# A change to a kernel

A Trainium2 kernel in Tile for eight cores. Each change is traced through the code before it is run; then its result is given, and at the end why.

## The inputs

From the reference program:

~~~python
D_MODEL = 1024
BATCH = 1
SEQ = 256
DEPTH = 2
HEAD_DIM = D_MODEL // 8
DILATED_CONFIGS = ((128, 1), (512, 4), (2048, 16))
N_GROUPS = len(DILATED_CONFIGS)
N_SLOT_HEADS = 4
N_ATTN_HEADS = N_GROUPS * N_SLOT_HEADS
QKV_WIDTH = 3 * N_ATTN_HEADS * HEAD_DIM
ATTN_WIDTH = N_SLOT_HEADS * HEAD_DIM
N_MEM = 256
N_MEM_HEADS = 4
MEM_WIDTH = N_MEM_HEADS * HEAD_DIM
N_FOURIER_GROUPS = 4
FOURIER_GROUP_DIM = HEAD_DIM
FOURIER_WIDTH = N_FOURIER_GROUPS * FOURIER_GROUP_DIM
MIX_WIDTH = ATTN_WIDTH + MEM_WIDTH
D_FF = ((8 * D_MODEL // 3 + 255) // 256) * 256
N_EXPERTS = 8
TOP_K = 2
D_FF_EXPERT = 7 * D_MODEL // 2
ALPHA = (2.0 * DEPTH) ** 0.25
BETA = (8.0 * DEPTH) ** -0.25
LN_EPS = 1e-5
NEG_INF = -1e30
N_EVEN = (DEPTH + 1) // 2
N_ODD = DEPTH // 2
kernel_name = "hybrid_dilated_fourier_memory_moe_encoder"
~~~

The reference program's inputs, by name, type and shape, before any split over the cores:

~~~text
x: bfloat16 [1, 256, 1024]
mem: bfloat16 [1, 256, 1024]
a_w_in: bfloat16 [1, 1024, 5120]
a_w_mem_kv: bfloat16 [1, 1024, 1024]
a_w_out: bfloat16 [1, 1024, 1024]
a_ln1_g: bfloat16 [1, 1024]
a_ln1_b: bfloat16 [1, 1024]
a_ffn_gate: bfloat16 [1, 1024, 2816]
a_ffn_up: bfloat16 [1, 1024, 2816]
a_ffn_down: bfloat16 [1, 2816, 1024]
a_ln2_g: bfloat16 [1, 1024]
a_ln2_b: bfloat16 [1, 1024]
b_w_in: bfloat16 [1, 1024, 1024]
b_fourier_g: bfloat16 [1, 4, 128]
b_w_mem_kv: bfloat16 [1, 1024, 1024]
b_w_out: bfloat16 [1, 1024, 1024]
b_ln1_g: bfloat16 [1, 1024]
b_ln1_b: bfloat16 [1, 1024]
b_router_w: bfloat16 [1, 1024, 8]
b_router_b: bfloat16 [1, 8]
b_moe_gate: bfloat16 [1, 8, 1024, 3584]
b_moe_up: bfloat16 [1, 8, 1024, 3584]
b_moe_down: bfloat16 [1, 8, 3584, 1024]
b_ln2_g: bfloat16 [1, 1024]
b_ln2_b: bfloat16 [1, 1024]
~~~

## The kernel

This version passes the check below. Parts that the changes do not touch are left out, as marked.

~~~python
import numpy as np
import concourse.bass as bass
from concourse import mybir
F32 = mybir.dt.float32
BF = mybir.dt.bfloat16
I32 = mybir.dt.int32
ALU = mybir.AluOpType
AF = mybir.ActivationFunctionType
AX = mybir.AxisListType
GROUPS = [list(range(8))]
ALL = ("core_a", "core_b", "hbm")
ALPHA = float(4.0 ** 0.25)
EPS = 1e-5
BIG = 1e34
def input_shard_spec():
    return {
        "a_ffn_gate": (None, None, ALL),
        "a_ffn_up": (None, None, ALL),
        "a_ffn_down": (None, ALL, None),
        "b_moe_gate": (None, ALL, None, None),
        "b_moe_up": (None, ALL, None, None),
        "b_moe_down": (None, ALL, None, None),
    }
def _bf16(a):
    import ml_dtypes
    return np.ascontiguousarray(a).astype(ml_dtypes.bfloat16)
def _constants():
    p = np.arange(128)
    ident = np.eye(128, dtype=np.float32)
    u = np.zeros((128, 2, 257), np.float32)
    for t in range(2):
        u[:, t, :256] = (t * 128 + p)[:, None] < np.arange(256)[None, :]
        u[:, t, 256] = 1.0
    iota_f = np.broadcast_to(np.arange(256, dtype=np.float32), (128, 256))
    ang = 2 * np.pi * np.outer(p, p) / 128
    cd = np.cos(ang) / np.sqrt(128.0)
    nsd = -np.sin(ang) / np.sqrt(128.0)
    common = np.concatenate([ident, u.reshape(128, 514), iota_f, cd, nsd], axis=1)
    dil = ((64, 1), (64, 4), (64, 16))
    q = np.arange(256)
    core_b = np.zeros((8, 128, 1024), np.float32)
    core_f = np.zeros((8, 128, 152), np.float32)
    slopes = np.exp2(-(np.arange(1, 13, dtype=np.float32) * np.float32(8.0 / 12)))
    for c in range(8):
        if c < 6:
            g, a = c // 2, c % 2
            side, d = dil[g]
            diff = q[None, :] - q[:, None]
            ok = (diff % d == 0) & (np.abs(diff) <= side * d)
            dm = np.where(ok, np.abs(diff), BIG)
            for h in range(2):
                sl = -slopes[g * 4 + 2 * a + h]
                hi = np.float32(_bf16(np.array([sl]))[0])
                core_f[c, :, h] = hi
                core_f[c, :, 20 + h] = sl - hi
            rel = [a, 2 + a, 4 + a]
        else:
            dm = np.zeros((256, 256))
            rel = [c]
        core_b[c, :, 0:512] = dm.reshape(2, 128, 256).transpose(1, 0, 2).reshape(128, 512)
        half = c // 4
        s = np.arange(256)
        sp = half * 128 + p
        ang = 2 * np.pi * np.outer(s, sp) / 256
        cs = np.concatenate([np.cos(ang), np.sin(ang)], axis=1) / 16.0
        core_b[c, :, 512:1024] = cs.reshape(2, 128, 256).transpose(1, 0, 2).reshape(128, 512)
        core_f[c, :, 2:10] = -1e30
        for r in rel:
            core_f[c, :, 2 + r] = 0.0
        core_f[c, 0:8, 10:18] = np.eye(8)
        core_f[c, c, 18] = 1.0
        core_f[c, :, 22] = p
        core_f[c, :, 23] = p + 128
        core_f[c, :, 24:152] = ident * ALPHA
    dist = np.concatenate([_bf16(core_b[:, :, 0:512]), core_f.view(_bf16(ident).dtype)], axis=2)
    return _bf16(common), np.ascontiguousarray(dist), _bf16(core_b[:, :, 512:1024])
def kernel(tc, ins, outs):
    nc = tc.nc
    common_np, dist_np, dft_np = _constants()
    cst_common = nc.inline_tensor(common_np, name="cst_common")
    cst_dist = nc.inline_tensor(dist_np, name="cst_dist")
    cst_dft = nc.inline_tensor(dft_np, name="cst_dft")
    V, A, P, S, G = nc.vector, nc.scalar, nc.tensor, nc.sync, nc.gpsimd
    from contextlib import ExitStack
    with ExitStack() as es:
        ET = mybir.EngineType
        es.enter_context(tc.manual_schedule(engines={ET.SP, ET.Activation, ET.PE, ET.DVE}))
        keep = es.enter_context(tc.sbuf_pool(name="keep", bufs=1))
        psp = es.enter_context(tc.psum_pool(name="psp", bufs=4))
        def pbig(dt=F32):
            return psp.tile([128, 512 if dt == F32 else 1024], dt, tag="big", name="pbig")
        def ph(dt=F32):
            return psp.tile([128, 512 if dt == F32 else 1024], dt, tag="h", name="ph", bufs=3)
        warm_bank = [psp.tile([128, 512], F32, tag="w", name="warm", bufs=1)]
        zb = keep.tile([128, 512], BF, name="zb")
        V.memset(zb[:], 0.0)
        def warm(n):
            for _ in range(n):
                P.matmul(warm_bank[0][:], lhsT=zb[:, 0:128], rhs=zb[:], start=True, stop=True)
        cmn = keep.tile([128, 1154], BF, name="cmn")
        cb = keep.tile([128, 512 + 304], BF, name="cb")
        cft = keep.tile([128, 512], BF, name="cft")
        cf = cb[:, 512:816].bitcast(F32)
        ident = cmn[:, 0:128]
        cd = cmn[:, 898:1026]
        nsd = cmn[:, 1026:1154]
        iota_f = cmn[:, 642:898]
        alphaI = cf[:, 24:152]
        BLK, XO = 24576, 6 * 24576 + 16384
        arena = es.enter_context(tc.sbuf_pool(name="arena", bufs=1))
        cur = {}
        def at(region, shape, dt, name):
            n = int(np.prod(shape[1:])) * (2 if dt == BF else 4)
            o = cur.get(region, region)
            cur[region] = o + (n + 31) // 32 * 32
            return arena.tile(shape, dt, name=name, offset=o)
        wg = [arena.tile([128, 8, 512], BF, name=f"wg{j}", offset=j * BLK) for j in range(4)]
        wu = [arena.tile([128, 8, 512], BF, name=f"wu{j}", offset=j * BLK + 8192) for j in range(4)]
        wd = [arena.tile([128, 4, 1024], BF, name=f"wd{j}", offset=j * BLK + 16384) for j in range(4)]
        R4, R5, R6, RX = 4 * BLK, 5 * BLK, 6 * BLK, XO + 8192
        xr = at(R4, [128, 2, 1024], BF, "xr")
        mr = at(R4, [128, 2, 1024], BF, "mr")
# ... lines 123 to 132 left out
        S.dma_start(out=xr[:, 0, :], in_=xin[:, 0, :])
        S.dma_start(out=cmn[:, 0:128], in_=cst_common[:, 0:128])
        S.dma_start(out=xr[:, 1, :], in_=xin[:, 1, :])
        S.dma_start(out=mr[:], in_=ins["mem"][0].rearrange("(t p) d -> p t d", p=128))
# ... lines 137 to 142 left out
        gb = keep.tile([128, 72], F32, name="gb")
        ones = keep.tile([128, 128], F32, name="ones")
        xres = keep.tile([128, 8, 32], F32, name="xres")
        k2T = keep.tile([128, 256], BF, name="k2T")
        v2 = keep.tile([128, 2, 128], BF, name="v2")
        w2in = at(XO, [128, 8, 256], BF, "w2in")
        w2out = at(XO, [128, 2, 1024], BF, "w2out")
        rw = keep.tile([128, 8, 8], BF, name="rw")
        rwf = keep.tile([128, 8, 8], F32, name="rwf")
        src = keep.tile([128, 8, 8, 32], BF, name="src")
        recv = keep.tile([128, 8, 256], BF, name="recv")
        every = keep.tile([128, 8, 256], BF, name="every")
        lgx = keep.tile([8, 8, 32], F32, name="lgx")
        lgs = keep.tile([8, 32], F32, name="lgs")
        lgc = keep.tile([8, 1], F32, name="lgc")
        pay = keep.tile([128, 256], BF, name="pay")
        zt = keep.tile([128, 8, 32], F32, name="zt")
        sq = keep.tile([128, 8, 32], F32, name="sq")
        st = keep.tile([128, 64], F32, name="st")
        ms = keep.tile([128, 64], F32, name="ms")
        tm = keep.tile([128, 64], F32, name="tm")
        onesb = keep.tile([128, 128], BF, name="onesb")
        epsc = keep.tile([128, 1], F32, name="epsc")
        SYNC = mybir.DependencyInfo(mybir.DependencyClass.Sync, mybir.DependencyReason.DATA)
        queue = []
        def pump(us, after):
            while queue and us > 0.3:
                us -= queue[0][0]
                for d in queue.pop(0)[1]():
                    if after is not None:
                        tc.add_manual_dep(d.ins, after.ins.name, SYNC, reason="pace")
        def rsqrt(o, i):
            A.activation(out=o, in_=i, func=AF.Ln, bias=epsc[:, 0:1], scale=1.0)
            return A.activation(out=o, in_=o, func=AF.Exp, scale=-0.5)
        def table(silu):
            A.preload_act_table_set("silu_and_others" if silu else "natural_log_exp_and_others")
        table(False)
        def copy(eng, o, i):
            return A.activation(out=o, in_=i, func=AF.Copy) if eng is A else V.tensor_copy(o, i)
        def a2a():
            with tc.collective(replica_groups=GROUPS, shared_outs=[recv[:]], sems=1) as cc:
                (sem,) = cc.sems
                inc = cc.remote_dma_broadcast_einops(
                    recv[:], src[:].rearrange("p s b t -> p s (b t)"), remote_sem=sem,
                    rearrange="R p S f -> S p R f")
                cc.wait_inc(sem, inc, acquire=[recv[:]])
        def ag(dst, s, pat="R p f -> S p R f"):
            with tc.collective(replica_groups=GROUPS, shared_outs=[dst], sems=1) as cc:
                (sem,) = cc.sems
                inc = cc.remote_dma_broadcast_einops(dst, s, remote_sem=sem, repeat=pat)
                cc.wait_inc(sem, inc, acquire=[dst])
        def agx(extra=False):
            dst = every[:].rearrange("p b (r t) -> p b r t", r=8)
            with tc.collective(replica_groups=GROUPS, shared_outs=[every[:], lgx[:]] if extra else [every[:]],
                               sems=2 if extra else 1) as cc:
                if extra:
                    inc2 = cc.remote_dma_broadcast_einops(lgx[:], lgs[:], remote_sem=cc.sems[1],
                                                          repeat="R p f -> S p R f")
                inc = cc.remote_dma_broadcast_einops(dst, pay[:].rearrange("p (b t) -> p b t", b=8),
                                                     remote_sem=cc.sems[0], repeat="R p b t -> S p b R t")
                if extra:
                    cc.wait_inc(cc.sems[1], inc2, acquire=[lgx[:]])
                cc.wait_inc(cc.sems[0], inc, acquire=[every[:]])
        xflat = xres[:].rearrange("p b t -> p (b t)")
        def residual():
            ps = pbig()
            P.matmul(ps[:, 0:256], lhsT=alphaI, rhs=xflat, start=True, stop=False, skip_group_check=True)
            return ps
        def layernorm(ps, gi, bi, n=(0, 0, 0), router=False, last=False):
            for r in range(8):
                P.matmul(ps[:, 0:256], lhsT=ident, rhs=recv[:, r, :], start=False, stop=r == 7, skip_group_check=True)
            z = ps[:, 0:256].rearrange("p (b t) -> p b t", b=8)
            bt = lambda ap: ap.rearrange("p b t -> p t b")
            A.activation(out=sq[:].rearrange("p b t -> p (b t)"), in_=ps[:, 0:256], func=AF.Square)
            i = V.tensor_reduce(out=st[:, 0:32], in_=bt(z), axis=AX.X, op=ALU.add)
            pump(n[0], i)
            pm, pe = ph(), ph()
            P.matmul(pm[:, 0:32], lhsT=ones[:], rhs=st[:, 0:32], start=True, stop=True)
            i = V.tensor_reduce(out=st[:, 32:64], in_=bt(sq[:]), axis=AX.X, op=ALU.add)
            pump(n[1], i)
            warm(1)
            P.matmul(pe[:, 0:32], lhsT=ones[:], rhs=st[:, 32:64], start=True, stop=True)
            i = V.tensor_copy(ms[:, 0:32], pm[:, 0:32])
            pump(n[2], i)
            V.tensor_tensor(out=tm[:, 0:32], in0=ms[:, 0:32], in1=ms[:, 0:32], op=ALU.mult)
            V.tensor_tensor(out=tm[:, 32:64], in0=pe[:, 0:32], in1=tm[:, 0:32], op=ALU.subtract)
            rsqrt(tm[:, 0:32], tm[:, 32:64])
            bc = lambda ap: ap.unsqueeze(1).to_broadcast([128, 8, 32])
            bg = lambda ap: ap.unsqueeze(2).to_broadcast([128, 8, 32])
            V.tensor_tensor(out=zt[:], in0=z, in1=bc(ms[:, 0:32]), op=ALU.subtract)
            V.tensor_tensor(out=sq[:], in0=zt[:], in1=bg(gb[:, gi * 8:gi * 8 + 8]), op=ALU.mult)
            if router:
                psm = ph()
                for b in range(8):
                    P.matmul(psm[0:8, 32:64], lhsT=rwf[:, b, :], rhs=sq[:, b, :], start=b == 0, stop=b == 7)
                V.tensor_tensor(out=lgs[:], in0=psm[0:8, 32:64], in1=tm[0:8, 0:32], op=ALU.mult)
                V.tensor_scalar(out=lgs[:], in0=lgs[:], scalar1=lgc[:, 0:1], scalar2=None, op0=ALU.add)
            V.tensor_tensor(out=zt[:], in0=sq[:], in1=bc(tm[:, 0:32]), op=ALU.mult)
            i = V.tensor_tensor(out=pay[:].rearrange("p (b t) -> p b t", b=8), in0=zt[:],
                                in1=bg(gb[:, bi * 8:bi * 8 + 8]), op=ALU.add)
            if not last:
                V.tensor_tensor(out=xres[:], in0=zt[:], in1=bg(gb[:, bi * 8:bi * 8 + 8]), op=ALU.add)
            return i
        def evac_y(j, ps):
            return copy(V if j % 2 == 0 else A, src[:, :, 2 * j:2 * j + 2, :].rearrange("p s b t -> p b s t"),
                        ps[:].rearrange("p (b s t) -> p b s t", b=2, s=8))
        win = ins["a_w_in"][0].rearrange("(c p) f -> p c f", p=128)
        wmk = ins["a_w_mem_kv"][0].rearrange("(c p) f -> p c f", p=128)
        own = lambda t, lo, hi: t[bass.ds(pid, 1), :, lo:hi].rearrange("o p f -> (o p) f")
        def either(t, a, b, between):
            i1 = S.dma_start(out=t, in_=a, cond=pid < 6, bounds_check="skip_entire_dma")
            between()
            i2 = S.dma_start(out=t, in_=b, cond=pid >= 6, bounds_check="skip_entire_dma")
            tc.declare_no_dep(i2.ins, i1.ins, reason="only one of the two runs")
            return i1
        def reads(mm, load):
            tc.add_manual_dep(mm.ins, load.ins.name, SYNC, reason="either load")
        S.dma_start(out=wq[:], in_=win[:, :, bass.ds(pid * 256 + ismem * 3072, 256)])
        wk_a = either(wk[:], win[:, :, bass.ds(pid * 256 + 1536, 256)], wmk[:, :, bass.ds(par * 256, 256)],
                      lambda: S.dma_start(out=cb[:], in_=own(cst_dist, 0, 816)))
        wv_a = either(wv[:], win[:, :, bass.ds(pid * 256 + 3072, 256)], wmk[:, :, bass.ds(par * 256 + 512, 256)],
                      lambda: S.dma_start(out=wo[:], in_=ins["a_w_out"][
                          0, bass.ds(par * 256 + ismem * 512, 256), :].rearrange("(c p) d -> p c d", p=128)))
        V.memset(ones[:], 1.0 / 1024.0)
        V.memset(onesb[:], 1.0)
        V.memset(epsc[:], EPS)
        mg = ins["b_moe_gate"][0, 0].rearrange("(c p) f -> p c f", p=128)
        mu = ins["b_moe_up"][0, 0].rearrange("(c p) f -> p c f", p=128)
        md = ins["b_moe_down"][0, 0].rearrange("(c p) d -> p c d", p=128)
        wkv = ins["b_w_mem_kv"][0].rearrange("(c p) f -> p c f", p=128)
        w2i = ins["b_w_in"][0].rearrange("(c p) f -> p c f", p=128)
        def dma(out, in_, us):
            return us, lambda: [S.dma_start(out=out, in_=in_)]
        def pair(t, w, i):
            return [dma(t[:, c:c + 4, i * 128:(i + 1) * 128], w[:, c:c + 4, bass.ds(grp * 128 + i * 512, 128)], 0.75)
                    for c in (0, 4)]
        def halves(t, w):
            return [dma(t[:, c:c + 4, :], w[:, c:c + 4, :], 1.1) for c in (0, 4)]
        for i, k in enumerate(("a_ln1_g", "a_ln1_b", "a_ln2_g", "a_ln2_b", "b_ln1_g", "b_ln1_b", "b_ln2_g",
                               "b_ln2_b")):
            G.dma_start(out=gr[i * 8:(i + 1) * 8, :], in_=ins[k][0].rearrange("(b p) -> b p", p=128))
        G.dma_start(out=gr[64:65, 0:8], in_=ins["b_router_b"][:, :])
        G.dma_start(out=gr[65:66, :], in_=ins["b_fourier_g"][0, bass.ds(grp, 1), :])
        queue += halves(fg, ins["a_ffn_gate"][0].rearrange("(c p) f -> p c f", p=128))
        queue += halves(fu, ins["a_ffn_up"][0].rearrange("(c p) f -> p c f", p=128))
        queue += [dma(fd[:, i, :], ins["a_ffn_down"][0, i * 128:i * 128 + 128, :], 0.8) for i in range(2)]
        queue += [dma(fd[0:96, 2, :], ins["a_ffn_down"][0, 256:352, :], 0.6)] + pair(w2kv, wkv, 0) + pair(w2kv, wkv, 1)
        queue += [dma(cmn[:, 128:1154], cst_common[:, 128:1154], 0.8), dma(cft[:], own(cst_dft, 0, 512), 0.4)]
        queue += pair(w2in, w2i, 0) + pair(w2in, w2i, 1)
        queue += [dma(w2out[:, i, :], ins["b_w_out"][0, bass.ds(grp * 128 + i * 512, 128), :], 0.8) for i in range(2)]
        queue += [dma(rw[:], ins["b_router_w"][0].rearrange("(c p) e -> p c e", p=128), 0.45)]
        def block(j):
            q = []
            for t, w in ((wg, mg), (wu, mu)):
                for c in range(0, 8, 2):
                    q.append((0.8, lambda t=t, w=w, c=c: dma(t[j][:, c:c + 2, :], w[:, c:c + 2, j * 512:(j + 1) * 512], 0)[1]()))
            if j < 6:
                for i in range(4):
                    q.append((0.8, lambda i=i: dma(wd[j][:, i, :], md[:, j * 4 + i, :], 0)[1]()))
            return q
        for j in range(4):
            queue += block(j)
        pump(4.0, None)
        warm(8)
        xmT = at(R5, [128, 2, 8, 256], BF, "xmT")
        def transposed(i, r):
            for t in range(2):
                for k in range(2):
                    pt = pbig(BF)
                    for c in range(4):
                        P.transpose(pt[:, c * 128:(c + 1) * 128],
                                    r[:, t, (4 * k + c) * 128:(4 * k + c + 1) * 128], ident)
                    copy(A if k else V, xmT[:, i, 4 * k:4 * k + 4, t * 128:(t + 1) * 128],
                         pt[:, 0:512].rearrange("p (c f) -> p c f", c=4))
        transposed(0, xr)
        warm(2)
        transposed(1, mr)
        qT = at(R5, [128, 2, 256], BF, "qT")
        kT = at(R5, [128, 2, 256], BF, "kT")
        vv = at(R5, [128, 2, 256], BF, "vv")
        dg = at(R6, [128, 2, 2, 128], BF, "dg")
        pq = ph()
        for h in range(2):
            for c in range(8):
                P.matmul(pq[:, h * 256:(h + 1) * 256], lhsT=wq[:, c, h * 128:(h + 1) * 128],
                         rhs=xmT[:, 0, c, :], start=c == 0, stop=c == 7)
        A.activation(out=qT[:].rearrange("p h f -> p (h f)"), in_=pq[:], func=AF.Copy, scale=float(128 ** -0.5))
        for h in range(2):
            for i, c in ((0, h), (1, 20 + h)):
                V.tensor_scalar(out=dg[:, h, i, :], in0=ident, scalar1=cf[:, c:c + 1], scalar2=None, op0=ALU.mult)
        xkv = lambda c, lo, n: xmT[:, bass.ds(ismem, 1), c, lo:lo + n].rearrange("p o f -> p (o f)")
        for h in range(2):
            pk = ph()
# ... lines 336 to 348 left out
        for t in range(2):
# ... lines 350 to 356 left out
            for h in range(2):
                k = t * 2 + h
                last = A.activation(out=pr[:, t, h, :], in_=sc[t][:, h * 256:(h + 1) * 256], func=AF.Exp,
                                    bias=nm[:, k:k + 1], scale=1.0, accum_out=ml[:, 4 + k:5 + k])
        V.tensor_copy(xres[:], xmT[:, 0, :, bass.ds(pid * 32, 32)])
        pv = ph()
        for t in range(2):
            for c in range(8):
                reads(P.matmul(pv[:, t * 256:(t + 1) * 256], lhsT=xkv(c, t * 128, 128), rhs=wv[:, c, :],
                               start=c == 0, stop=c == 7), wv_a)
        copy(A, vv[:].rearrange("p t f -> p (t f)"), pv[:])
        mlx = at(R6, [128, 8, 8], F32, "mlx")
        pump(2.5, last)
        ag(mlx[:], ml[:])
        prT = at(R5, [128, 2, 2, 2, 128], BF, "prT")
        for t in range(2):
            pt = ph(BF)
            for h in range(2):
                for kc in range(2):
                    o = (h * 2 + kc) * 128
                    P.transpose(pt[:, o:o + 128], pr[:, t, h, kc * 128:(kc + 1) * 128], ident)
            copy(V, prT[:, t].rearrange("p h k q -> p (h k q)"), pt[:, 0:512])
        po = pbig()
        for t in range(2):
# ... lines 381 to 385 left out
        pt = ph(BF)
# ... lines 387 to 390 left out
        V.tensor_tensor(out=mm[:], in0=mlx[:, :, 0:4], in1=cf[:, 2:10].unsqueeze(2).to_broadcast([128, 8, 4]),
                        op=ALU.add)
        mx = at(R6, [128, 4], F32, "mx")
        V.tensor_reduce(out=mx[:], in_=mm[:].rearrange("p r k -> p k r"), axis=AX.X, op=ALU.max)
        ee = at(R6, [128, 9, 4], F32, "ee")
        V.tensor_tensor(out=ee[:, 0:8, :], in0=mm[:], in1=mx[:].unsqueeze(1).to_broadcast([128, 8, 4]),
                        op=ALU.subtract)
        V.tensor_tensor(out=ee[:, 8, :], in0=ml[:, 0:4], in1=mx[:], op=ALU.subtract)
        A.activation(out=ee[:].rearrange("p r k -> p (r k)"), in_=ee[:].rearrange("p r k -> p (r k)"), func=AF.Exp)
        V.tensor_tensor(out=mm[:], in0=ee[:, 0:8, :], in1=mlx[:, :, 4:8], op=ALU.mult)
        V.tensor_reduce(out=mx[:], in_=mm[:].rearrange("p r k -> p k r"), axis=AX.X, op=ALU.add)
        V.reciprocal(mx[:], mx[:])
        hw = at(R6, [128, 4], F32, "hw")
        last = V.tensor_tensor(out=hw[:], in0=ee[:, 8, :], in1=mx[:], op=ALU.mult)
        pump(2.2, last)
        ob = at(R5, [128, 4, 128], BF, "ob")
        pt = ph(BF)
        for t in range(2):
            V.tensor_tensor(out=ob[:, 2 * t:2 * t + 2, :], in0=po[:, t * 256:(t + 1) * 256].rearrange("p (h d) -> p h d", h=2),
                            in1=hw[:, 2 * t:2 * t + 2].unsqueeze(2).to_broadcast([128, 2, 128]), op=ALU.mult)
            for h in range(2):
                o = h * 256 + t * 128
                P.transpose(pt[:, o:o + 128], ob[:, t * 2 + h, :], ident)
        oT = at(R6, [128, 2, 256], BF, "oT")
        copy(V, oT[:].rearrange("p h q -> p (h q)"), pt[:, 0:512])
        warm(1)
        for j in range(4):
            py = pbig()
            for i in range(2):
                for h in range(2):
                    b = 2 * j + i
                    P.matmul(py[:, i * 256:(i + 1) * 256], lhsT=wo[:, h, b * 128:(b + 1) * 128], rhs=oT[:, h, :],
                             start=h == 0, stop=h == 1)
            last = evac_y(j, py)
        pump(3.2, last)
        a2a()
        ps = residual()
        warm(6)
        last = layernorm(ps, 0, 1, n=(1.6, 0.8, 0.8))
        table(True)
        pump(3.2, last)
        agx()
        warm(12)
        hs = at(RX, [128, 3, 256], F32, "hs")
        ha = at(RX, [128, 3, 256], BF, "ha")
        for f in range(3):
            m = 128 if f < 2 else 96
            pg = ph()
            for w, o in ((fg, 0), (fu, 256)):
                for c in range(8):
                    P.matmul(pg[0:m, o:o + 256], lhsT=w[:, c, f * 128:f * 128 + m],
                             rhs=every[:, c, :], start=c == 0, stop=c == 7)
            last = A.activation(out=hs[0:m, f, :], in_=pg[0:m, 0:256], func=AF.Silu)
            pump((3.2, 2.4, 1.6)[f], last)
            V.tensor_tensor(out=ha[0:m, f, :], in0=hs[0:m, f, :], in1=pg[0:m, 256:512], op=ALU.mult)
        pys = [pbig() for _ in range(4)]
        for part in ((0, 1), (2,)):
            for j in range(4):
                for i in range(2):
                    for f in part:
                        m = 128 if f < 2 else 96
                        b = 2 * j + i
                        P.matmul(pys[j][:, i * 256:(i + 1) * 256], lhsT=fd[0:m, f, b * 128:(b + 1) * 128],
                                 rhs=ha[0:m, f, :], start=f == 0 and i == 0, stop=f == 2, skip_group_check=True)
                if part == (2,):
                    last = evac_y(j, pys[j])
        table(False)
        pump(3.2, last)
        a2a()
        pk = ph()
        for c in range(8):
            P.matmul(pk[:, 0:256], lhsT=w2kv[:, c, 0:128], rhs=xmT[:, 1, c, :], start=c == 0, stop=c == 7)
        copy(A, k2T[:], pk[:, 0:256])
        pv = ph()
        for t in range(2):
            for c in range(8):
                P.matmul(pv[:, t * 128:(t + 1) * 128], lhsT=xmT[:, 1, c, t * 128:(t + 1) * 128],
                         rhs=w2kv[:, c, 128:256], start=c == 0, stop=c == 7)
        copy(A, v2[:].rearrange("p t f -> p (t f)"), pv[:, 0:256])
        V.tensor_copy(rwf[:], rw[:])
        ps = residual()
        pc = ph()
        for b in range(8):
            P.matmul(pc[0:8, 0:1], lhsT=rwf[:, b, :], rhs=gb[:, 40 + b:41 + b], start=b == 0, stop=b == 7)
        V.tensor_tensor(out=lgc[:], in0=pc[0:8, 0:1], in1=gb[0:8, 64:65], op=ALU.add)
        last = layernorm(ps, 2, 3, n=(1.6, 0.8, 0.8))
        pump(3.2, last)
        agx()
        V.memset(src[:], 0.0)
        ps = residual()
        warm(10)
        cur[RX] = RX
        cur.pop(XO)
        for j in (4, 5, 6):
            wg.append(arena.tile([128, 8, 512], BF, name=f"wg{j}", offset=j * BLK))
            wu.append(arena.tile([128, 8, 512], BF, name=f"wu{j}", offset=j * BLK + 8192))
            if j < 6:
                wd.append(arena.tile([128, 4, 1024], BF, name=f"wd{j}", offset=j * BLK + 16384))
            queue += block(j)
        pq, pu0, ps2, pu1 = ph(), ph(), ph(), pbig()
        pu = (pu0, pu1)
        def proj_u(t):
            for c in range(8):
                P.matmul(pu[t][:, 0:128], lhsT=every[:, c, t * 128:(t + 1) * 128], rhs=w2in[:, c, 0:128],
                         start=c == 0, stop=c == 7)
# ... lines 496 to 499 left out
        last = A.activation(out=q2T[:], in_=pq[:, 0:128], func=AF.Copy, scale=float(128 ** -0.5))
# ... lines 501 to 507 left out
        V.bn_stats(out=bs[:, 0, :], in_=pu0[:, 0:128])
        m2 = at(RX, [128, 1], F32, "m2")
        V.tensor_reduce(out=m2[:], in_=ps2[:, 0:256], axis=AX.X, op=ALU.max)
        V.bn_aggr(out=mv[:, 0, :], in_=bs[:, 0, :])
        last = V.tensor_scalar(out=m2[:], in0=m2[:], scalar1=-1.0, scalar2=None, op0=ALU.mult)
        pump(1.6, last)
        V.bn_stats(out=bs[:, 1, :], in_=pu1[:, 0:128])
        p2e = at(RX, [128, 256], BF, "p2e")
        l2 = at(RX, [128, 1], F32, "l2")
        A.activation(out=p2e[:], in_=ps2[:, 0:256], func=AF.Exp, bias=m2[:, 0:1], scale=1.0, accum_out=l2[:, 0:1])
        V.bn_aggr(out=mv[:, 1, :], in_=bs[:, 1, :])
# ... lines 519 to 521 left out
        last = V.tensor_scalar(out=p2n[:], in0=p2e[:], scalar1=l2[:, 0:1], scalar2=None, op0=ALU.mult)
# ... lines 523 to 527 left out
        pt = ph(BF)
# ... lines 529 to 537 left out
        last = A.activation(out=tt[:], in_=p1[:, 0:256], func=AF.Copy, scale=gb[:, 65:66])
# ... lines 539 to 549 left out
        for k in (1, 0):
            for j in range(2):
                for i in range(4):
                    b = 4 * j + i
                    P.matmul(pys[j][:, i * 128:(i + 1) * 128], lhsT=w2out[:, k, b * 128:(b + 1) * 128],
                             rhs=mixT[:, k, :], start=k == 1 and i == 0, stop=k == 0, skip_group_check=True)
        for j in range(2):
            last = copy(A if j else V, src[:, bass.ds(half * 4, 4), 4 * j:4 * j + 4, :].rearrange("p s b t -> p b s t"),
                        pys[j][:].rearrange("p (b s t) -> p b s t", b=4, s=4))
        pump(3.2, last)
        a2a()
        warm(7)
        last = layernorm(ps, 4, 5, n=(1.6, 0.8, 0.8), router=True)
        pump(999, last)
        agx(True)
        warm(6)
        psm = ph()
        for t in range(2):
            P.matmul(psm[:, t * 9:(t + 1) * 9], lhsT=lgx[:, t * 4:(t + 1) * 4, :].rearrange("p r t -> p (r t)"),
                     rhs=cf[0:8, 10:19], start=True, stop=True)
        lg = at(RX, [128, 2, 9], F32, "lg")
        V.tensor_copy(lg[:].rearrange("p t e -> p (t e)"), psm[:, 0:18])
        mx8 = at(RX, [128, 2, 8], F32, "mx8")
        for t in range(2):
            V.max(out=mx8[:, t, :], in_=lg[:, t, 0:8])
        mk = at(RX, [128, 2], F32, "mk")
        V.tensor_tensor(out=mk[:], in0=lg[:, :, 8], in1=mx8[:, :, 1], op=ALU.is_ge)
        mkb = at(RX, [128, 2], BF, "mkb")
        V.tensor_copy(mkb[:], mk[:])
        mb = at(RX, [128, 2, 128], BF, "mb")
        V.tensor_copy(mb[:], mk[:].unsqueeze(2).to_broadcast([128, 2, 128]))
        for t in range(2):
            for t2 in range(2):
                P.matmul(psm[:, 64 + t:65 + t], lhsT=cmn[:, 128 + t2 * 257 + t * 128:128 + t2 * 257 + (t + 1) * 128],
                         rhs=mkb[:, t2:t2 + 1], start=t2 == 0, stop=t2 == 1)
        for t2 in range(2):
            P.matmul(psm[:, 66:67], lhsT=onesb[:], rhs=mkb[:, t2:t2 + 1], start=t2 == 0, stop=t2 == 1)
        x3 = src[:].rearrange("p s b t -> p (s b t)").rearrange("p (t f) -> p t f", t=2)
        pts = []
        for t in range(2):
            for k in range(2):
                pt = pbig(BF)
                for b in range(4):
                    P.transpose(pt[:, b * 128:(b + 1) * 128], every[:, 4 * k + b, t * 128:(t + 1) * 128], ident)
                pts.append(pt)
        ni = at(RX, [128, 1], I32, "ni")
        V.tensor_scalar(out=ni[:], in0=psm[:, 66:67], scalar1=1.0, scalar2=None, op0=ALU.max)
        pos = at(RX, [128, 2], F32, "pos")
        V.tensor_copy(pos[:], psm[:, 64:66])
        sel = at(RX, [128, 2, 256], BF, "sel")
        for t in range(2):
            V.tensor_scalar(out=sel[:, t, :], in0=iota_f, scalar1=pos[:, t:t + 1], scalar2=mk[:, t:t + 1],
                            op0=ALU.is_equal, op1=ALU.mult)
        for q, eng in ((0, A), (1, V), (2, A), (3, A)):
            copy(eng, x3[:, q // 2, (q % 2) * 512:(q % 2 + 1) * 512], pts[q][:, 0:512])
        SHP = {}
        for eng in (P, A, V):
            nreg = eng.value_load(ni[0:1, 0:1], min_val=1, max_val=256)
            shp = eng.shape_register(0)
            eng.move_shape([shp], [[(1, nreg)]])
            SHP[eng] = shp
        on = lambda eng, ap: ap.shape_from_register(SHP[eng])
        xe = at(XO, [128, 8, 256], BF, "xe")
        for j in range(4):
            px = pbig()
            for i in range(2):
                b = 2 * j + i
                for t in range(2):
                    P.matmul(on(P, px[:, i * 256:(i + 1) * 256]), lhsT=x3[:, t, b * 128:(b + 1) * 128],
                             rhs=on(P, sel[:, t, :]), start=t == 0, stop=t == 1, skip_group_check=True)
            for i in range(2):
                b = 2 * j + i
                eng = A if j % 2 else V
                copy(eng, on(eng, xe[:, b, :]), on(eng, px[:, i * 256:(i + 1) * 256]))
        dd = at(RX, [128, 2, 2], F32, "dd")
        V.tensor_tensor(out=dd[:, :, 0], in0=mx8[:, :, 1], in1=mx8[:, :, 0], op=ALU.subtract)
        V.tensor_tensor(out=dd[:, :, 1], in0=lg[:, :, 8], in1=mx8[:, :, 0], op=ALU.subtract)
        A.activation(out=dd[:].rearrange("p t e -> p (t e)"), in_=dd[:].rearrange("p t e -> p (t e)"), func=AF.Exp)
        table(True)
        we = at(RX, [128, 2], F32, "we")
        V.tensor_scalar(out=we[:], in0=dd[:, :, 0], scalar1=1.0, scalar2=None, op0=ALU.add)
        V.reciprocal(we[:], we[:])
        V.tensor_tensor(out=we[:], in0=we[:], in1=dd[:, :, 1], op=ALU.mult)
        V.tensor_tensor(out=we[:], in0=we[:], in1=mk[:], op=ALU.mult)
        wb = at(RX, [128, 2, 128], BF, "wb")
        V.tensor_copy(wb[:], we[:].unsqueeze(2).to_broadcast([128, 2, 128]))
        swT = at(RX, [128, 2, 256], BF, "swT")
        wbs = at(RX, [128, 256], F32, "wbs")
        def scatter_weights():
            pp, pw = ph(), ph()
            for t in range(2):
                P.matmul(pp[:, 0:256], lhsT=mb[:, t, :], rhs=cmn[:, 128 + t * 257:128 + t * 257 + 256],
                         start=t == 0, stop=t == 1)
            for t in range(2):
                P.matmul(pw[:, t * 128:(t + 1) * 128], lhsT=wb[:, t, :], rhs=ident, start=True, stop=True)
            V.tensor_copy(wbs[:], pw[:, 0:256])
            for s in range(2):
                V.scalar_tensor_tensor(out=swT[:, s, :], in0=pp[:, 0:256], scalar=cf[:, 22 + s:23 + s], in1=wbs[:],
                                       op0=ALU.is_equal, op1=ALU.mult)
        gp = [psp.tile([128, 512], F32, tag="w", name="gp0", bufs=1)]
        up = [ph()]
        yp = [pbig() for _ in range(4)]
        act = [at(XO, [128, 2, 256], BF, f"act{i}") for i in range(3)]
        sg = [at(RX, [128, 2, 256], F32, f"sg{i}") for i in range(2)]
        def down(fs, j):
            for f in fs:
                w = wd[f // 4][:, f % 4, :]
                for b in (2 * j, 2 * j + 1):
                    P.matmul(on(P, yp[j][:, (b % 2) * 256:(b % 2) * 256 + 256]),
                             lhsT=w[:, b * 128:(b + 1) * 128], rhs=on(P, act[(f // 2) % 3][:, f % 2, :]),
                             start=f == 0 and b % 2 == 0, stop=f == 27, skip_group_check=True)
        for t_ in sg:
            G.memset(t_[:], 0.0)
        for it in range(14):
# ... lines 664 to 679 left out
            if it == 2:
                wd.append(arena.tile([128, 4, 1024], BF, name="wd6", offset=0))
                S.dma_start(out=wd[6][:], in_=md[:, 24:28, :])
            if it > 0:
                for f in (2 * it - 2, 2 * it - 1):
                    for j in range(4):
                        down((f,), j)
        yT = every
        for j in range(4):
            down((26, 27), j)
            eng = A if j % 2 else V
            for b in (2 * j, 2 * j + 1):
                copy(eng, on(eng, yT[:, b, :]), on(eng, yp[j][:, (b % 2) * 256:(b % 2) * 256 + 256]))
        yy = xe[:].rearrange("p b f -> p (b f)").rearrange("p (t f) -> p t f", t=2)
        for s in range(2):
            for k in range(2):
                pt = ph(BF)
                for b in range(4):
                    P.transpose(pt[:, b * 128:(b + 1) * 128], yT[:, 4 * k + b, s * 128:(s + 1) * 128], ident)
                copy(A if k else V, yy[:, s, k * 512:(k + 1) * 512], pt[:, 0:512])
        for j in range(4):
            py = pbig()
            for i in range(2):
                b = 2 * j + i
                for s in range(2):
                    P.matmul(py[:, i * 256:(i + 1) * 256], lhsT=yy[:, s, b * 128:(b + 1) * 128], rhs=swT[:, s, :],
                             start=s == 0, stop=s == 1)
            last = evac_y(j, py)
        table(False)
        a2a()
        ps = residual()
        warm_bank[0] = psp.tile([128, 512], F32, tag="w", name="warm2", bufs=1)
        warm(6)
        layernorm(ps, 6, 7, last=True)
        fin = arena.tile([32, 1024], BF, name="fin", offset=2 * BLK)
        for k in range(2):
            pt = ph(BF)
            for b in range(4):
                P.transpose(pt[0:32, b * 128:(b + 1) * 128], pay[:, (4 * k + b) * 32:(4 * k + b + 1) * 32], ident)
            copy(A if k else V, fin[:, k * 512:(k + 1) * 512], pt[0:32, 0:512])
        allf = arena.tile([32, 8, 1024], BF, name="allf", offset=BLK)
        ag(allf[:], fin[:])
        S.dma_start(out=outs[0][0].rearrange("(r p) d -> p r d", p=32), in_=allf[:])
~~~

## The check

Each version is built for the chip and then run in the instruction-level simulator with its race detector on. The run must end, and the outputs must be finite and agree with the reference within bounds. A version can fail by a data race, a semaphore race, a deadlock, NaN or inf, wrong values, a read of memory that it has not written, or a refusal by the build. The simulator fills memory that was never written with NaN and refuses most reads of bytes that still belong to an earlier tile. Tile gives a tile its slot at its first write; tiles of one tag take their slots in the order in which the code first writes them, while other ready work may be reordered; a deadlock over slots is found when the kernel is built. The race detector takes semaphore waits and drains, with what follows from them, as order. Queue order serves between TensorE's matmuls and transposes, except in the row-tile case below; on another engine it does not order a compute instruction's write after an earlier compute instruction's read, whatever the distance. It also counts as data races, when nothing orders them, two engines on one PSUM bank and 32-partition quadrant, reads included; two matmuls from different row tiles of one tiling mode into one bank and quadrant; and two Pool instructions in which different Q7 cores both read or both write the same 16 partitions, the cores being counted from each operand's start partition. A wait on an engine's compute instruction covers its earlier compute instructions. Most reads of SBUF or PSUM bytes last written under another tensor's name are refused, padding included.

## Change 1, to the kernel above

~~~diff
--- before.py
+++ after.py
@@ -27,19 +27,16 @@
 def _constants():
     p = np.arange(128)
     ident = np.eye(128, dtype=np.float32)
-    u = np.zeros((128, 2, 257), np.float32)
-    for t in range(2):
-        u[:, t, :256] = (t * 128 + p)[:, None] < np.arange(256)[None, :]
-        u[:, t, 256] = 1.0
+    tri = (p[:, None] < p[None, :]).astype(np.float32)
     iota_f = np.broadcast_to(np.arange(256, dtype=np.float32), (128, 256))
     ang = 2 * np.pi * np.outer(p, p) / 128
     cd = np.cos(ang) / np.sqrt(128.0)
     nsd = -np.sin(ang) / np.sqrt(128.0)
-    common = np.concatenate([ident, u.reshape(128, 514), iota_f, cd, nsd], axis=1)
+    common = np.concatenate([ident, tri, iota_f, cd, nsd], axis=1)
     dil = ((64, 1), (64, 4), (64, 16))
     q = np.arange(256)
     core_b = np.zeros((8, 128, 1024), np.float32)
-    core_f = np.zeros((8, 128, 152), np.float32)
+    core_f = np.zeros((8, 128, 24), np.float32)
     slopes = np.exp2(-(np.arange(1, 13, dtype=np.float32) * np.float32(8.0 / 12)))
     for c in range(8):
         if c < 6:
@@ -71,7 +68,6 @@
         core_f[c, c, 18] = 1.0
         core_f[c, :, 22] = p
         core_f[c, :, 23] = p + 128
-        core_f[c, :, 24:152] = ident * ALPHA
     dist = np.concatenate([_bf16(core_b[:, :, 0:512]), core_f.view(_bf16(ident).dtype)], axis=2)
     return _bf16(common), np.ascontiguousarray(dist), _bf16(core_b[:, :, 512:1024])
 def kernel(tc, ins, outs):
@@ -97,15 +93,16 @@
         def warm(n):
             for _ in range(n):
                 P.matmul(warm_bank[0][:], lhsT=zb[:, 0:128], rhs=zb[:], start=True, stop=True)
-        cmn = keep.tile([128, 1154], BF, name="cmn")
-        cb = keep.tile([128, 512 + 304], BF, name="cb")
+        cmn = keep.tile([128, 768], BF, name="cmn")
+        cb = keep.tile([128, 560], BF, name="cb")
         cft = keep.tile([128, 512], BF, name="cft")
-        cf = cb[:, 512:816].bitcast(F32)
+        cf = cb[:, 512:560].bitcast(F32)
         ident = cmn[:, 0:128]
-        cd = cmn[:, 898:1026]
-        nsd = cmn[:, 1026:1154]
-        iota_f = cmn[:, 642:898]
-        alphaI = cf[:, 24:152]
+        tri = cmn[:, 128:256]
+        iota_f = cmn[:, 256:512]
+        cd = cmn[:, 512:640]
+        nsd = cmn[:, 640:768]
+        alphaI = keep.tile([128, 128], F32, name="alphaI")[:]
         BLK, XO = 24576, 6 * 24576 + 16384
         arena = es.enter_context(tc.sbuf_pool(name="arena", bufs=1))
         cur = {}
@@ -147,7 +144,7 @@
         v2 = keep.tile([128, 2, 128], BF, name="v2")
         w2in = at(XO, [128, 8, 256], BF, "w2in")
         w2out = at(XO, [128, 2, 1024], BF, "w2out")
-        rw = keep.tile([128, 8, 8], BF, name="rw")
+        rw = keep.tile([8, 1024], BF, name="rw")
         rwf = keep.tile([128, 8, 8], F32, name="rwf")
         src = keep.tile([128, 8, 8, 32], BF, name="src")
         recv = keep.tile([128, 8, 256], BF, name="recv")
@@ -259,7 +256,7 @@
             tc.add_manual_dep(mm.ins, load.ins.name, SYNC, reason="either load")
         S.dma_start(out=wq[:], in_=win[:, :, bass.ds(pid * 256 + ismem * 3072, 256)])
         wk_a = either(wk[:], win[:, :, bass.ds(pid * 256 + 1536, 256)], wmk[:, :, bass.ds(par * 256, 256)],
-                      lambda: S.dma_start(out=cb[:], in_=own(cst_dist, 0, 816)))
+                      lambda: S.dma_start(out=cb[:], in_=own(cst_dist, 0, 560)))
         wv_a = either(wv[:], win[:, :, bass.ds(pid * 256 + 3072, 256)], wmk[:, :, bass.ds(par * 256 + 512, 256)],
                       lambda: S.dma_start(out=wo[:], in_=ins["a_w_out"][
                           0, bass.ds(par * 256 + ismem * 512, 256), :].rearrange("(c p) d -> p c d", p=128)))
@@ -287,10 +284,10 @@
         queue += halves(fu, ins["a_ffn_up"][0].rearrange("(c p) f -> p c f", p=128))
         queue += [dma(fd[:, i, :], ins["a_ffn_down"][0, i * 128:i * 128 + 128, :], 0.8) for i in range(2)]
         queue += [dma(fd[0:96, 2, :], ins["a_ffn_down"][0, 256:352, :], 0.6)] + pair(w2kv, wkv, 0) + pair(w2kv, wkv, 1)
-        queue += [dma(cmn[:, 128:1154], cst_common[:, 128:1154], 0.8), dma(cft[:], own(cst_dft, 0, 512), 0.4)]
+        queue += [dma(cmn[:, 128:768], cst_common[:, 128:768], 0.5), dma(cft[:], own(cst_dft, 0, 512), 0.4)]
         queue += pair(w2in, w2i, 0) + pair(w2in, w2i, 1)
         queue += [dma(w2out[:, i, :], ins["b_w_out"][0, bass.ds(grp * 128 + i * 512, 128), :], 0.8) for i in range(2)]
-        queue += [dma(rw[:], ins["b_router_w"][0].rearrange("(c p) e -> p c e", p=128), 0.45)]
+        queue += [dma(rw[:], ins["b_router_w"][0].rearrange("(c p) e -> c (p e)", p=128), 0.1)]
         def block(j):
             q = []
             for t, w in ((wg, mg), (wu, mu)):
@@ -302,7 +299,7 @@
             return q
         for j in range(4):
             queue += block(j)
-        pump(4.0, None)
+        pump(4.6, None)
         warm(8)
         xmT = at(R5, [128, 2, 8, 256], BF, "xmT")
         def transposed(i, r):
@@ -317,6 +314,7 @@
         transposed(0, xr)
         warm(2)
         transposed(1, mr)
+        V.tensor_scalar(out=alphaI, in0=ident, scalar1=ALPHA, scalar2=None, op0=ALU.mult)
         qT = at(R5, [128, 2, 256], BF, "qT")
         kT = at(R5, [128, 2, 256], BF, "kT")
         vv = at(R5, [128, 2, 256], BF, "vv")
@@ -366,7 +364,7 @@
                                start=c == 0, stop=c == 7), wv_a)
         copy(A, vv[:].rearrange("p t f -> p (t f)"), pv[:])
         mlx = at(R6, [128, 8, 8], F32, "mlx")
-        pump(2.5, last)
+        pump(3.1, last)
         ag(mlx[:], ml[:])
         prT = at(R5, [128, 2, 2, 2, 128], BF, "prT")
         for t in range(2):
@@ -402,7 +400,7 @@
         V.reciprocal(mx[:], mx[:])
         hw = at(R6, [128, 4], F32, "hw")
         last = V.tensor_tensor(out=hw[:], in0=ee[:, 8, :], in1=mx[:], op=ALU.mult)
-        pump(2.2, last)
+        pump(3.3, last)
         ob = at(R5, [128, 4, 128], BF, "ob")
         pt = ph(BF)
         for t in range(2):
@@ -428,7 +426,7 @@
         warm(6)
         last = layernorm(ps, 0, 1, n=(1.6, 0.8, 0.8))
         table(True)
-        pump(3.2, last)
+        pump(3.8, last)
         agx()
         warm(12)
         hs = at(RX, [128, 3, 256], F32, "hs")
@@ -455,7 +453,7 @@
                 if part == (2,):
                     last = evac_y(j, pys[j])
         table(False)
-        pump(3.2, last)
+        pump(3.7, last)
         a2a()
         pk = ph()
         for c in range(8):
@@ -467,14 +465,17 @@
                 P.matmul(pv[:, t * 128:(t + 1) * 128], lhsT=xmT[:, 1, c, t * 128:(t + 1) * 128],
                          rhs=w2kv[:, c, 128:256], start=c == 0, stop=c == 7)
         copy(A, v2[:].rearrange("p t f -> p (t f)"), pv[:, 0:256])
-        V.tensor_copy(rwf[:], rw[:])
+        pt = ph(BF)
+        for e in range(8):
+            P.transpose(pt[:, e * 8:(e + 1) * 8], rw[:].rearrange("c (p e) -> c e p", e=8)[:, e, :], ident[0:8, 0:8])
+        V.tensor_copy(rwf[:], pt[:, 0:64].rearrange("p (e c) -> p c e", e=8))
         ps = residual()
         pc = ph()
         for b in range(8):
             P.matmul(pc[0:8, 0:1], lhsT=rwf[:, b, :], rhs=gb[:, 40 + b:41 + b], start=b == 0, stop=b == 7)
         V.tensor_tensor(out=lgc[:], in0=pc[0:8, 0:1], in1=gb[0:8, 64:65], op=ALU.add)
         last = layernorm(ps, 2, 3, n=(1.6, 0.8, 0.8))
-        pump(3.2, last)
+        pump(4.8, last)
         agx()
         V.memset(src[:], 0.0)
         ps = residual()
@@ -578,10 +579,9 @@
         V.tensor_copy(mkb[:], mk[:])
         mb = at(RX, [128, 2, 128], BF, "mb")
         V.tensor_copy(mb[:], mk[:].unsqueeze(2).to_broadcast([128, 2, 128]))
-        for t in range(2):
-            for t2 in range(2):
-                P.matmul(psm[:, 64 + t:65 + t], lhsT=cmn[:, 128 + t2 * 257 + t * 128:128 + t2 * 257 + (t + 1) * 128],
-                         rhs=mkb[:, t2:t2 + 1], start=t2 == 0, stop=t2 == 1)
+        P.matmul(psm[:, 64:65], lhsT=tri, rhs=mkb[:, 0:1], start=True, stop=True)
+        P.matmul(psm[:, 65:66], lhsT=onesb[:], rhs=mkb[:, 0:1], start=True, stop=False)
+        P.matmul(psm[:, 65:66], lhsT=tri, rhs=mkb[:, 1:2], start=False, stop=True)
         for t2 in range(2):
             P.matmul(psm[:, 66:67], lhsT=onesb[:], rhs=mkb[:, t2:t2 + 1], start=t2 == 0, stop=t2 == 1)
         x3 = src[:].rearrange("p s b t -> p (s b t)").rearrange("p (t f) -> p t f", t=2)
@@ -607,8 +607,13 @@
             nreg = eng.value_load(ni[0:1, 0:1], min_val=1, max_val=256)
             shp = eng.shape_register(0)
             eng.move_shape([shp], [[(1, nreg)]])
-            SHP[eng] = shp
-        on = lambda eng, ap: ap.shape_from_register(SHP[eng])
+            more = (nreg - 1) // 128
+            SHP[eng, 0] = shp
+            for k, w in ((1, 128), (2, 256), (3, 512)):
+                if (eng is P) != (k == 3):
+                    SHP[eng, k] = eng.shape_register(k)
+                    eng.move_shape([SHP[eng, k]], [[(1, more * (w - 1) + 1)]])
+        on = lambda eng, ap, k=0: ap.shape_from_register(SHP[eng, k])
         xe = at(XO, [128, 8, 256], BF, "xe")
         for j in range(4):
             px = pbig()
@@ -637,9 +642,9 @@
         wbs = at(RX, [128, 256], F32, "wbs")
         def scatter_weights():
             pp, pw = ph(), ph()
-            for t in range(2):
-                P.matmul(pp[:, 0:256], lhsT=mb[:, t, :], rhs=cmn[:, 128 + t * 257:128 + t * 257 + 256],
-                         start=t == 0, stop=t == 1)
+            P.matmul(pp[:, 0:128], lhsT=mb[:, 0, :], rhs=tri, start=True, stop=True)
+            P.matmul(pp[:, 128:256], lhsT=mb[:, 0, :], rhs=onesb[:], start=True, stop=False)
+            P.matmul(pp[:, 128:256], lhsT=mb[:, 1, :], rhs=tri, start=False, stop=True)
             for t in range(2):
                 P.matmul(pw[:, t * 128:(t + 1) * 128], lhsT=wb[:, t, :], rhs=ident, start=True, stop=True)
             V.tensor_copy(wbs[:], pw[:, 0:256])
@@ -691,32 +696,44 @@
             for b in (2 * j, 2 * j + 1):
                 copy(eng, on(eng, yT[:, b, :]), on(eng, yp[j][:, (b % 2) * 256:(b % 2) * 256 + 256]))
         yy = xe[:].rearrange("p b f -> p (b f)").rearrange("p (t f) -> p t f", t=2)
-        for s in range(2):
-            for k in range(2):
-                pt = ph(BF)
-                for b in range(4):
-                    P.transpose(pt[:, b * 128:(b + 1) * 128], yT[:, 4 * k + b, s * 128:(s + 1) * 128], ident)
-                copy(A if k else V, yy[:, s, k * 512:(k + 1) * 512], pt[:, 0:512])
+        for k in range(2):
+            pt = ph(BF)
+            for b in range(4):
+                P.transpose(pt[:, b * 128:(b + 1) * 128], yT[:, 4 * k + b, 0:128], ident)
+            copy(A if k else V, yy[:, 0, k * 512:(k + 1) * 512], pt[:, 0:512])
+        for k in range(2):
+            pt = ph(BF)
+            for b in range(4):
+                P.matmul(on(P, pt[:, b * 128:(b + 1) * 128], 1), lhsT=yT[:, 4 * k + b, 128:256], rhs=on(P, ident, 1),
+                         start=True, stop=True, is_transpose=True)
+            eng = A if k else V
+            copy(eng, on(eng, yy[:, 1, k * 512:(k + 1) * 512], 3), on(eng, pt[:, 0:512], 3))
         for j in range(4):
             py = pbig()
             for i in range(2):
                 b = 2 * j + i
-                for s in range(2):
-                    P.matmul(py[:, i * 256:(i + 1) * 256], lhsT=yy[:, s, b * 128:(b + 1) * 128], rhs=swT[:, s, :],
-                             start=s == 0, stop=s == 1)
+                P.matmul(py[:, i * 256:(i + 1) * 256], lhsT=yy[:, 0, b * 128:(b + 1) * 128], rhs=swT[:, 0, :],
+                         start=True, stop=False, skip_group_check=True)
+                P.matmul(on(P, py[:, i * 256:(i + 1) * 256], 2), lhsT=yy[:, 1, b * 128:(b + 1) * 128],
+                         rhs=on(P, swT[:, 1, :], 2), start=False, stop=True, skip_group_check=True)
             last = evac_y(j, py)
         table(False)
         a2a()
         ps = residual()
         warm_bank[0] = psp.tile([128, 512], F32, tag="w", name="warm2", bufs=1)
-        warm(6)
+        warm(8)
         layernorm(ps, 6, 7, last=True)
-        fin = arena.tile([32, 1024], BF, name="fin", offset=2 * BLK)
+        fin = [arena.tile([32, 512], BF, name=f"fin{k}", offset=2 * BLK + k * 1024) for k in range(2)]
+        allf = [arena.tile([32, 8, 512], BF, name=f"allf{k}", offset=BLK + k * 8192) for k in range(2)]
         for k in range(2):
             pt = ph(BF)
             for b in range(4):
                 P.transpose(pt[0:32, b * 128:(b + 1) * 128], pay[:, (4 * k + b) * 32:(4 * k + b + 1) * 32], ident)
-            copy(A if k else V, fin[:, k * 512:(k + 1) * 512], pt[0:32, 0:512])
-        allf = arena.tile([32, 8, 1024], BF, name="allf", offset=BLK)
-        ag(allf[:], fin[:])
-        S.dma_start(out=outs[0][0].rearrange("(r p) d -> p r d", p=32), in_=allf[:])
+            copy(V if k else A, fin[k][:], pt[0:32, 0:512])
+        with tc.collective(replica_groups=GROUPS, shared_outs=[allf[0][:], allf[1][:]], sems=2) as cc:
+            incs = [cc.remote_dma_broadcast_einops(allf[k][:], fin[k][:], remote_sem=cc.sems[k],
+                                                   repeat="R p f -> S p R f") for k in range(2)]
+            for k in range(2):
+                cc.wait_inc(cc.sems[k], incs[k], acquire=[allf[k][:]])
+        for k in range(2):
+            S.dma_start(out=outs[0][0].rearrange("(r p) d -> p r d", p=32)[:, :, k * 512:(k + 1) * 512], in_=allf[k][:])
~~~

### Trace

1. The hunks in order.
 - `_constants`: `tri` [128,128] replaces `u`; common becomes 128+128+256+128+128 = 768 columns; `core_f` shrinks to 24 fp32 columns.
 - Tiles: `cmn` 768, `cb` 560, `alphaI` its own fp32 [128,128] tile, `rw` [8,1024].
 - Loads: `cb` 560 columns, `cmn[:,128:768]`, `rw` as `c (p e)`; pump budgets grow.
 - `alphaI` is computed on Vector after `transposed(1, mr)`.
 - Router: eight transposes into a `ph(BF)`, then a copy to `rwf`.
 - Prefix sums and `scatter_weights` use `tri` and `onesb`.
 - Shape registers 1, 2, 3 with counts from `more`.
 - Tail: `yy` second half, dynamic-shape transposes, copies and matmuls.
 - End: `fin`, `allf` split in two, one collective with two semaphores, two output DMAs.

2. Constant offsets: ident 0:128, tri 128:256, iota 256:512, cd 512:640, nsd 640:768. They match the concatenation. `core_f` uses columns 0 to 23; 24 fp32 are 48 bf16, and 512+48 = 560. The bitcast starts at byte 1024, a multiple of 4. No printed line still reads `cf[:, 24:152]` or `cmn` beyond 768. The omitted lines use `cd` and `nsd` by name or not; they are unchanged, so the names carry.

3. `alphaI`: who writes it before `residual()`? `V.tensor_scalar(out=alphaI, in0=ident, scalar1=ALPHA ...)` writes all 128 columns. ident is loaded by the DMA of `cmn[:, 0:128]`, already used by the transposes. 2^0.5 is applied to bf16 ones, giving fp32 ALPHA as before. First read is the PE matmul in `residual()`, much later in trace order, so Tile adds the wait. `alphaI` is an AP of the tile, like the former slice. Closed.

4. `rw`: source `(c p) e -> c (p e)` with p=128 gives [8, 1024], each row contiguous over p and e. Element (c, p*8+e) is router[c*128+p, e]. View `c (p e) -> c e p` at `[:, e, :]` is [8,128], step 8 elements. `P.transpose(pt[:, e*8:(e+1)*8], in [8,128], ident[0:8,0:8])` gives [128, 8]: in.T, with K=8 and identity 8x8. Output columns e*8+c. The copy rearranges `p (e c) -> p c e`, giving `rwf[p,c,e]`. Correct. The output is bf16 with even runs starting at 16-byte offsets, so every pair is an aligned word. The stationary operand has step 8 elements, within the FWL range in the Trainium skill's TensorE page.

5. Is `rw` loaded before that transpose is traced? The queue is popped in order; an unpopped DMA would leave `rw` unwritten in trace order. Costs before `rw`: fg 2.2, fu 2.2, fd 1.6, then 0.6, pairs 3.0, cmn 0.5, cft 0.4, w2in 3.0, w2out 1.6, rw 0.1: 15.2 in total. Pumps before the read: 4.6, 3.1, 3.3, 3.2, layernorm 1.6+0.8+0.8, 3.8, 3.2+2.4+1.6, 3.7. The sum exceeds 32, and each pump overshoots or stops only at 0.3. Thus `rw` and the first blocks are issued earlier, and the tri/cmn load too.

6. Do the larger pumps issue something too early? Blocks 0 to 3 total 12 × 0.8 × 4 = 38.4. Their tiles sit at offsets 0 to 98304; the offsets of some early tiles are in lines left out (123–132, wq, wk, fg and so on). An arena tile's write at an overlapping offset waits for the earlier tile's last read. Cumulative before the 4.8 pump: about 32.1 plus 3.2 from the second layernorm, so 35.3, then 40.1, plus small overshoot. Before: 4.0+2.5+2.2+3.2+3.2+3.2+7.2+3.2+3.2+3.2 = 35.1, against total need of 53.6+0.35 change. Weights 15.2 leave blocks: by the first a2a 14.2 is issued; layernorm brings 17.4; so block 0 begins during the first layernorm, after attention. Before the change, the queue prefix was 15.85 and the cumulative there 11.9+3.2 = 15.1, then 18.3.

7. Which tiles do blocks overwrite then? At 17.4, about 2.2 of block 0 (wg0, offset 0) is issued while fg, fu, fd are still to be read. Their offsets are in the left-out lines. After 3.8: 21.2, so about 7 pieces of block 0; after the FFN pumps 28.4, which is block 1; after 3.7, 32.1, about 17 of block 0 and 1 pieces. In the old code: 18.3 gives 2.5, then 25.5 gives 9.7, 28.7 gives 12.9, against 13.2 and 16.9 now. The old schedule already reaches wg1 around block 0's end (9.6) during the FFN; now wu1 and wg1 (9.6 to 16) are reached. If fg lay at block 1, the old code would touch wg1 in the FFN at 9.7 only marginally. w2kv and xmT are read after the second a2a; xmT is at R5, outside blocks 0–3. The deciding offsets are left out, so no conclusion is drawn.

8. Prefix sums. `psm[:,64]`: out[m] = sum_p tri[p,m] mkb[p,0], p<m: count of earlier tokens. Column 65: all of tile 0 plus tri on tile 1. These equal the old u products, since u[:,0,128:256] was all ones and u[:,1,0:128] zero. Start flags: column 65's start clears the bank bits, but column 64 is finished and its data stays. Column 65's second matmul finds its bit set by the first. `onesb` is 1.0 everywhere. `scatter_weights` follows the same pattern: pp[:,128:256] group runs without an intervening start in that bank. Correct.

9. Shape registers. `more = (nreg-1)//128` is 0 or 1 for nreg 1..256. Counts: k=1 1 or 128, k=2 1 or 256, k=3 1 or 512. `(eng is P) != (k == 3)` gives PE k=1,2, and A and V k=3. Uses: `on(P, ..., 1)`, `on(P, ..., 2)`, `on(eng, ..., 3)`: every key exists. Register indices 1..3 are legal as far as shown.

10. Tail with more = 0 (n ≤ 128). The transposes take rhs `ident` count 1 and write one bf16 column per block: odd count zeroes the next half-word by the Trainium skill's PSUM page. Harmless for values. lhsT `yT[:, .., 128:256]` is read in full, 128 columns as stationary. Who wrote yT[128:256]? yT is `every`, fully written by the collective, and columns 0:n overwritten. Finite stale data. Output column 0 = sum over K of yT[k,128+m]·ident[k,0]: partition m gets yT[0,128+m], finite. Is a tile position fault possible? No.

11. Copy k=3 writes `yy[:,1,k*512]` count 1. Then the second matmul reads all of `yy[:,1,b*128:(b+1)*128]` as lhsT. yy is a view of `xe`. With more = 0, only columns 0 and 512 of half 1 are newly written; the rest are bytes of xe. Half 1 is xe blocks b=4..7, each written only in columns 0:n by `on(eng, xe[:, b, :])`. Columns n..255 of xe were never written under the name `xe`. Question: does any line fill them? `xe = at(XO, [128, 8, 256], BF, "xe")` is at XO, after `cur.pop(XO)`, so it takes the bytes of `w2in`, another tensor. No memset of xe is printed; `G.memset` covers `sg` only. In the passing code, `yy` was fully rewritten by 128-wide transposes and 512-wide copies, so this gap did not arise.

12. Does the matmul read those bytes? `lhsT=yy[:, 1, b*128:(b+1)*128]` has static shape; only rhs and out are shaped by register. rhs count 1 shortens the moving operand, not the stationary. So for n ≤ 128, the PE reads xe columns n..255, last written under `w2in`. That is refused as another tile's data. Expected n: top 2 of 8 over 256 tokens averages 64 per expert, so n ≤ 128 on some core is near certain; eight counts sum to 512, so at most four can exceed 128... at most three, in fact.

13. Could those bytes be under another fully written name? `act` tiles are also placed from XO by `at(XO, ...)`, after xe (xe advances the cursor by 4096), so they do not overlap. Nothing rewrites the xe gap; block 6's wg6 ends at 6·24576+16384 = XO. So the gap stays stale.

14. Remaining: `allf` split at BLK and BLK+8192, 8192 bytes each; `fin` 1024 bytes apart; each wait precedes its output DMA with its own semaphore. Even if the stale read were tolerated, the product would only touch output column 0 with swT[p,1,0], zero for slots ≥128, so finite stale data would vanish.

15. Forecast: the first failure is the PE's read of `yy[:, 1, ...]` bytes not written under `xe`, certain on any core with at most 128 tokens. The left-out weight offsets are a lesser doubt.

Verdict before the run: it reads memory that it has not written, or goes out of bounds (chance of passing: 14 in 100).

### Result

The version read memory that it had not written, or went out of bounds.

~~~text
concourse.bass_interp.WorkerFailure: Worker process crashed during simulation: 1 (exit code 1), 2 (exit code 1), 3 (exit code 1), 4 (exit code 1), 5 (exit code 1), 6 (exit code 1), 7 (exit code 1), 8 (exit code 1)
Worker 1 raised RuntimeError: Attempt to read data for sbuf tensor xe_1133 (id: 103) accessed memory that's potentially conflicting with
- w2in_226 (line 113, id: 39)
(The other workers' errors are in this exception's `raised`, and on stderr.)
~~~

## Trying a fix

Steps 11 and 12 found it: the read of `xe_1133` is the full-width `lhsT=yy[:, 1, b * 128:(b + 1) * 128]`, and `w2in_226` is the earlier owner at `XO`. All eight workers stop there. The unwritten gaps of blocks 4 to 7 need a full write.

~~~diff
--- before.py
+++ after.py
@@ -616,4 +616,5 @@
         on = lambda eng, ap, k=0: ap.shape_from_register(SHP[eng, k])
         xe = at(XO, [128, 8, 256], BF, "xe")
+        V.memset(xe[:, 4:8, :], 0.0)
         for j in range(4):
             px = pbig()
~~~

The second half of `yy` is exactly `xe[:, 4:8, :]`, so the memset gives every byte a finite value under the name `xe` before the gather; the shaped copies and matmuls stay. It adds no space, and Tile orders it after the last reads of `w2in`. Slots past 127 carry zero weight when `more` is 0. The first fault may hide another in the one-column transposes or the split final collective, neither yet proven. Chance of passing: 83 in 100.

The patched version passed the check.

The run confirms that the refused read is gone and that no further fault shows in the simulator; the patched version was not run on a chip. The memset cures the fault and keeps the whole change. The gather's copies into those blocks now wait for it, even with more than 128 tokens. "All eight workers stop there" goes too far: eight crashed, but only Worker 1's error is printed.

## Why change 1 failed

The deciding rule comes from the check: most reads of bytes last written under another tensor's name are refused, here that of the matmul's `lhsT`. A register shape on the moving operand and output does not shorten a static `lhsT`. Before the change, full 512-column copies overwrote both halves.

By the code a chip would likely be unharmed: the stale bytes are loaded weights, only output column 0 is touched, and `swT[:, 1, 0]` is zero because token 0's position is 0. Not run.

The trace in hindsight. Steps 11 and 12 decided it and hold; step 13 correctly excluded another writer.

Step 6 is false in "53.6+0.35 change": the old weight queue was 15.85 against 15.2, so the change is 0.65 and the old need 54.25. Step 7 is false in "about 17 of block 0 and 1 pieces": 32.1 less 15.2 is 16.9 in pump units, about 21 pieces of 0.8. Step 13 names the wrong tile: `wg6` ends at 6·24576+8192, and it is `wu6` that ends at `XO`; its conclusion stands.

Step 7 rested on left-out offsets. The patched version keeps the larger pumps, the `rw` transposes and the split `allf`, so those doubts close under the check.

To carry over. When a copy into a reused buffer is cut to a register-held shape, check that every operand that still reads it at full static shape, such as a matmul's stationary operand, finds bytes written under that buffer's own name, at the smallest register value.
